# A change to a kernel

A Trainium2 kernel in raw Bass. Each change is traced through the code before it is run; then its result is given, and at the end why.

## The inputs

From the reference program:

~~~python
D_MODEL = 1024
BATCH = 1
SEQ = 256
DEPTH = 2
CTX_LEN = 256
GRID_W = 64
N_MOD = 9
D_FF = 2816
NORM_EPS = 1e-6
RWKV_HEAD = 64
D_RWKV = 3 * D_MODEL // 4
RWKV_HEADS = D_RWKV // RWKV_HEAD
DECAY_RANK = 64
ICLR_RANK = 64
GATE_RANK = 128
DECAY_SCALE = 0.606531
GN_EPS = 64e-5
D_FOURIER = D_MODEL // 4
FOURIER_GROUPS = 4
FOURIER_GROUP = D_FOURIER // FOURIER_GROUPS
D_A_IN = 3 * D_RWKV + DECAY_RANK + ICLR_RANK + GATE_RANK
D_EVEN_IN = D_A_IN + D_FOURIER
D_MIX_EVEN = D_RWKV + D_FOURIER
D_CONV = 3 * D_MODEL // 4
CONV_WIDTH = 31
POOL_WIDTHS = (2, 4, 8, 16)
D_POOL = D_MODEL // 4
POOL_GROUP = D_POOL // len(POOL_WIDTHS)
D_ODD_IN = 2 * D_CONV + D_POOL
D_MIX_ODD = D_CONV + D_POOL
HEAD_DIM = 64
ATTN_GROUPS = ((128, 1), (512, 4), (2048, 16))
N_GROUPS = len(ATTN_GROUPS)
HEADS_PER_GROUP = 6
N_ATTN_HEADS = N_GROUPS * HEADS_PER_GROUP
ATTN_WIDTH = N_ATTN_HEADS * HEAD_DIM
ATTN_OUT_WIDTH = HEADS_PER_GROUP * HEAD_DIM
NUM_BUCKETS = 32
MAX_DISTANCE = 2048
def setup_inputs(seed=0):
    out = dict(first_inputs(seed))
    for name, value in second_inputs(seed + 1).items():
        if name != "x":
            out[name + "_2"] = value
    return out
def setup_inputs(seed=0):
    import zlib
    import numpy as np
    out = dict(_drawn_inputs(seed))
    spreads = {}
    factors = {'ctx': 3.959,
     'c_ctx': 5.756,
     'e_k_k': 7.526,
     'e_gn_w': 7.342,
     'e_gn_b': 28.0,
     'o_conv_b': 8.0,
     'o_cnorm_g': 6.131,
     'o_pool_scale': 4.365,
     'rel_bias_2': 8.0,
     'b_in_2': 8.0}
    for name, (base, spread) in spreads.items():
        noise = np.random.default_rng([zlib.crc32(name.encode()), seed]).standard_normal(out[name].shape)
        drawn = base * np.exp(spread * noise) if base else spread * noise
        out[name] = __import__('jax').numpy.asarray(drawn.astype(out[name].dtype))
    for name, factor in factors.items():
        out[name] = (out[name] * factor).astype(out[name].dtype)
    return out
~~~

## The kernel

This version passes the check below. Parts that the changes do not touch are left out, as marked.

~~~python
from contextlib import ExitStack, contextmanager
import numpy as np
import concourse.bass as bass
from concourse import mybir
F32 = mybir.dt.float32
ALU = mybir.AluOpType
ACT = mybir.ActivationFunctionType
AX_X = mybir.AxisListType.X
P = 128
D = 1024
KD = D // P
SEQ = 256
DFF = 2816
KF = DFF // P
# ... lines 15 to 29 left out
RING = 4
# ... lines 31 to 67 left out
def place_stages():
    table, slot, group = {}, 0, 0
    for name, slots, per_group, cut, matrix, layer, col in STREAM:
        st = Stage()
        st.slots, st.per_group, st.cut, st.matrix, st.layer, st.col = slots, per_group, cut, matrix, layer, col
        st.first, st.group = slot, group
        table[name] = st
        slot, group = slot + slots, group + slots // per_group
    return table
ST = place_stages()
VEC = {}
# ... lines 79 to 83 left out
    VEC[_name] = (_at, _n)
    _at += _n
NVEC = _at
# ... lines 87 to 90 left out
    def step(self, name):
        engine = name.split(".")[0]
        assert name not in self.found, name
        self.count[engine] = self.count.get(engine, 0) + 1
        self.found[name] = [self.count[engine], 0]
        if engine in self.open:
            self.open[engine].append(name)
        return self.sems[engine], 1
    def past(self, name, i=0):
        if self.known is None:
            return self.sems[name.split(".")[0]], 1
        at, per = self.known[name]
        return self.sems[name.split(".")[0]], (at + per * i if per else at)
# ... lines 104 to 118 left out
        self.pos = (st.first + j) % RING
        self.turn = (st.first + j) // RING + i
        g = j // st.per_group
        self.group = st.group + g + (RING // st.per_group) * i
        self.par = (st.group + g) % 2
# ... lines 124 to 127 left out
def program(nc, A, known):
    S = Steps(known)
    step, past = S.step, S.past
    with ExitStack() as ctx:
        def sb(name, *shape):
            return ctx.enter_context(nc.sbuf_tensor(name, [P, *shape], F32))
# ... lines 134 to 138 left out
        vec = sb("vec", NVEC)
        mod = sb("mod", 2, NMOD, KD, 2)
        gain = sb("gain", 2, 3, KD, 2)
        gate = sb("gate", 2, 3, KD, 2)
        ones = sb("ones", P)
        blk = sb("blk", P)
        ident = sb("ident", P)
        rs = sb("rs", 2, SEQ)
# ... lines 147 to 152 stand in the diff
        cursor = [0]
        def take(*shape):
            n = int(np.prod(shape))
# ... lines 156 to 163 left out
        def V(name, k=0, n=1):
            at = VEC[name][0]
            if isinstance(k, int):
                return vec[:, at + k:at + k + n]
            return vec[:, bass.ds(k + at, n)]
# ... lines 169 to 174 left out
        landed = [sem(f"slot{k}_landed") for k in range(RING)]
        slots_used = sem("slots_used")
        psum_free = sem("psum_free")
# ... lines 178 to 208 left out
        def slots_flat(name):
            st = ST[name]
            for j in range(st.slots):
                s = Slot(st, 0, 0)
                s.i, s.l, s.n, s.key = 0, j, st.first + j, f"{name}_u{j}"
                s.pos, s.turn = (st.first + j) % RING, (st.first + j) // RING
                g = j // st.per_group
                s.group, s.par, s.item = st.group + g, (st.group + g) % 2, g
                s.opens, s.half = j % st.per_group == 0, j % st.per_group
                s.closes = s.half == st.per_group - 1
                yield s
        def hidden_tile(l):
            return l // 2 + 11 * (l % 2)
        def pairs_of(s, name):
            return (4, 0) if name.endswith("_gu") else (min(4, 11 - 4 * s.half), 4 * s.half)
        def quarter(s, i, n=4):
            return ring[:, s.pos, 512 * i:512 * i + n * P]
        def summed_at(s, name):
# ... lines 227 to 239 stand in the diff
        def updated(name, g):
            return ST[name].group + g + 3
        def squares_of(name):
            return (y[:, 0:2], 1) if name == "n1" else (squares.unsqueeze(1), 2)
        JOINED = ("rp", "out")
        PROJECTIONS = {"qk_a": (0, 0), "v_a": (9, None), "qk_r": (14, 18), "v_r": (22, None), "g_r": (30, 34), "gate": (38, 50), "rp": (46, None), "out": (54, None)}
        def stage_of(name):
# ... lines 247 to 253 stand in the diff
        def projection_sums(s, name):
            return (late_sums if name[0] == "g" or stage_of(name)[0] in JOINED else early_sums)[:, s.n % 2]
        def projection_quads(s, name):
            return (late_quads if name[0] == "g" else early_quads)[:, s.n % 2]
        def joined_slots(l):
            return [(s, f"{n}{l}") for n in JOINED for s in slots_flat(f"{n}{l}")]
# ... lines 260 to 327 left out
        hid1 = arena[:, 0:KF * SEQ].rearrange("p (k s t) -> p k s t", k=KF, s=1)
# ... lines 329 to 335 left out
        raw_shift = take(2)
# ... lines 337 to 345 left out
        qk_a = take(18, SEQ)
        v_a = take(2, 1280)
        qk_r = take(16, SEQ)
        v_r = take(2, 2048)
        g_r = take(16, SEQ)
        gates = take(16, SEQ)
        brow = take(1280 + 2048)
        raw_final = arena[:, cursor[0]:cursor[0] + KD * SEQ].rearrange("p (k t) -> p k t", k=KD)
        strip = take(18, SEQ)
        scratch_at = cursor[0]
        sc_sb = take(2, 3 * SEQ)
        pt_sb = take(6, P)
# ... lines 358 to 414 left out
        def landed_by(name, s):
            return 16 * (s.turn + 1)
# ... lines 417 to 524 left out
        def _(pe):
# ... lines 526 to 566 left out
            def idle_products(n):
                for _ in range(n):
                    mm(ps[:, 7, 0:P], ones[:], blk[:], start=True, stop=True)
            def sums_behind(name, segs=1):
                sq, tiles = squares_of(name)
                groups = KD // tiles
                def group(g):
                    pe.wait_ge(*past(f"act.{name}_sq{g}"))
# ... lines 575 to 587 left out
            def raw_slot(s, stage, name, out, weights, last_sums):
                raw = raw_of(name)
                cols = raw.shape[2]
                pe.wait_ge(landed[s.pos], landed_by(stage, s))
                pe.wait_ge(psum_free, s.group + 1)
# ... lines 593 to 602 left out
                last.then_inc(slots_used, 1)
# ... lines 604 to 606 left out
            def means_behind(name, stage):
                def group(g):
                    pe.wait_ge(psum_free, updated(stage, g))
# ... lines 610 to 613 left out
                def behind(g):
                    if g:
                        group(g - 1)
# ... lines 617 to 633 stand in the diff
                        continue
                    first_of = s.l == (1 if name in RAW_NORM else 0)
                    pairs, base = pairs_of(s, stage)
                    tile = (lambda k: hid1[:, k, 0]) if down else src
                    far = KF // 2 if down else 4
                    sums = hid_sums if down else in_sums
# ... lines 640 to 645 left out
                    pe.wait_ge(landed[s.pos], landed_by(stage, s))
                    if s.opens:
                        pe.wait_ge(psum_free, s.group + 1)
                    if down and s.group == ST[stage].group:
                        pe.wait_ge(*past(f"dve.{name}_hid{base + pairs - 1}"))
                    for number in (1, 2, 5, 7, 6, 3, 4):
                        if number == 5:
                            pe.wait_ge(weights_summed, summed_at(s, stage))
# ... lines 654 to 657 left out
                        for j in range(pairs):
                            if not down and first_of and number < 3:
                                pe.wait_ge(*past(f"act.{normed}_y{j + 4 * (number - 1)}"))
                            last = mm(out, weights[number][:, j * P:(j + 1) * P], inputs[number](base + j),
                                      start=(s.opens and j == 0 and number in (1, 5)), stop=(s.closes and j == pairs - 1),
                                      skip_group_check=True)
                        if down and s.closes and number == 6:
                            last.then_inc(*step(f"pe.{s.key}_{number}"))
                    last.then_inc(slots_used, 1)
# ... lines 667 to 805 left out
            def chunk_rhs(u, j):
# ... lines 807 to 819 left out
                for hd in range(2):
                    k0 = k_lat[:, g, hd, c, 0] if c < LAT else k_mix[:, g, hd, 0, c - LAT]
                    last = mm(ps[:, 2, half[hd]], k0, v_tok[:, t % 2, c, half[hd]], start=(hd == 0), stop=False,
                              skip_group_check=True)
                if j < 3:
                    last = mm(ps[:, 2, 256:384], k_tok[:, g, c], v_tok[:, t % 2, c], start=False, stop=False,
                              skip_group_check=True)
# ... lines 827 to 1074 left out
            linear("o_out", y1, SEQ, behind=sums_of["n5"])
            seven("f2_1", y1, "n5", sums_of["n6"])
            pe.wait_ge(two_in, 80)
            mm(ps[0:18, 5, :], sc_sb[0:32, 0, 512:530], sc_sb[0:32, 0, 0:512], start=True, stop=True) \
# ... lines 1079 to 1085 stand in the diff
                    early, late = slice(0, P), slice(P, SEQ)
                    weights = {1: quarter(s, 0), 2: quarter(s, 1), 4: quarter(s, 3), 5: sums[:, 0], 6: sums[:, 1],
                               7: sums[:, 2], 3: sums[:, 3]}
# ... lines 1089 to 1091 left out
                    for number in numbers:
                        if number == 1:
                            pe.wait_ge(landed[s.pos], landed_by(name, s))
                            pe.wait_ge(psum_free, s.group + 1)
# ... lines 1096 to 1099 left out
                        for j in range(4):
                            if base == "qk_a" and s.l == first_h and number < 3:
                                pe.wait_ge(*past(f"act.{normed}_y{j + 4 * (number - 1)}"))
# ... lines 1103 to 1105 left out
                    if numbers[-1] == 4:
                        last.then_inc(slots_used, 1)
# ... lines 1108 to 1179 left out
                for name in (f"qk_a{l}", f"v_a{l}"):
                    for s in slots_flat(name):
                        if l == 0 and name == "qk_a0" and s.l == 0:
# ... lines 1183 to 1188 stand in the diff
                    s, name = with_attention[i // 2]
                    projected(s, name, HALF[i % 2])
                    n_s, n_t, n_v = attention_at(i)
                    if n_s is not None:
                        scores(n_s)
                    if n_v is not None:
# ... lines 1195 to 1209 left out
                for s in slots_flat(f"ap{l}"):
                    pe.wait_ge(landed[s.pos], landed_by(f"ap{l}", s))
                    pe.wait_ge(psum_free, s.group + 1)
# ... lines 1213 to 1216 left out
                    last.then_inc(slots_used, 1)
                pe.wait_ge(*past(f"dve.yb{l}_{RET_H - 1}"))
                behind = means_behind(f"ln{l}0", f"out{l}")
                for s, name in joined_slots(l):
                    wide = name[:2] == "rp"
                    base, far, tile, given = (4 * s.half, 8, g_r, ret_sums) if wide else (0, 4, y[:, 0], mix_sums)
# ... lines 1223 to 1228 left out
                    pe.wait_ge(landed[s.pos], landed_by(name, s))
                    if s.opens:
                        pe.wait_ge(psum_free, s.group + 1)
                    for number in (1, 2, 5, 7, 6, 3, 4):
# ... lines 1233 to 1238 left out
                        for j in range(base, base + 4):
                            last = mm(quarters_bank(s)[:, REGION[number]], weights[number][:, (j - base) * P:(j - base + 1) * P],
                                      inputs[number](j), start=(s.opens and j == base and number in (1, 5)),
                                      stop=(s.closes and j == base + 3), skip_group_check=True)
                        if s.closes and number == 6:
                            last.then_inc(*step(f"pe.{s.key}_6"))
# ... lines 1245 to 1253 stand in the diff
            def square(name, g, segs=1):
                sq, tiles = squares_of(name)
                act.wait_ge(psum_free, updated(BEFORE[name], g))
                f(sq[:, :, tiles * g:tiles * g + tiles], h[:, 0:segs, tiles * g:tiles * g + tiles, :], ACT.Square) \
                    .then_inc(*step(f"act.{name}_sq{g}"))
            def raw(name, g):
# ... lines 1260 to 1262 left out
                last.then_inc(*step(f"act.{name}_raw{g}"))
            def shift_column(name):
                l, c = RAW_AT[name]
                f(raw_tiles[:, :, SEQ:SEQ + 1], mod[:, l, 3 * c, :, 0:1], ACT.Copy).then_inc(*step(f"act.{name}_raw_shift"))
            def norm(name, segs, l, idx, final=False):
# ... lines 1268 to 1270 left out
                for k in range(KD):
                    if name == "n0" and k == 0:
                        act.wait_ge(*past("pe.shifts"))
                        f(shift_rows[0:2], ps[0:2, 6:8, :].rearrange("p a b -> p (a b)"), ACT.Copy).then_inc(*step("act.shifts"))
                        act.wait_ge(*past("dve.n0_shift"))
                    act.wait_ge(*past(f"dve.{name}_y{k}"))
                    if final:
                        last = f(h[:, 0, k], y[:, 0, k], ACT.Copy)
                    else:
                        for sgm in range(segs):
                            last = f(y[:, sgm, k], y[:, sgm, k], ACT.Identity,
                                     bias=mod[:, l, 3 * idx, k, sgm:sgm + 1])
                    last.then_inc(*step(f"act.{name}_y{k}"))
            def seven(name, normed=None):
                for s, stage in seven_slots(name):
                    if stage.endswith("_gu"):
                        act.wait_ge(slots_used, s.n + 1)
                    elif s.closes:
                        act.wait_ge(*past(f"pe.{s.key}_6"))
                    else:
                        continue
# ... lines 1292 to 1298 stand in the diff
                        if s.item == 0 and normed != "n6":
                            shift_column(normed)
                        square(normed, s.item)
                        if s.item not in RAW_BY_DVE[normed]:
                            raw(normed, s.item)
                    if stage.endswith("_gu"):
                        act.wait_ge(*past(f"dve.{s.key}_gate"))
# ... lines 1306 to 1312 left out
            f(cond_k[:].rearrange("p a b -> p (a b)"), V("cond", 0, 2 * KD), ACT.Silu).then_inc(*step("act.cond_k"))
# ... lines 1314 to 1318 left out
            for s in slots_flat("f1_0_gu"):
                act.wait_ge(slots_used, s.n + 1)
                if s.l == 0:
                    f(sg[:, s.par], ps[:, 4 * s.par, :], ACT.Silu).then_inc(*step(f"act.{s.key}"))
                    continue
                f(wide_quads[:, s.par, 7], wide_bank(s)[:, 0], ACT.Copy).then_inc(*step(f"act.{s.key}_one"))
                act.wait_ge(*past(f"dve.{s.key}_gate"))
                f(sg[:, s.par], wide_quads[:, s.par, 2:4].rearrange("p a t -> p (a t)"), ACT.Silu).then_inc(*step(f"act.{s.key}"))
# ... lines 1327 to 1332 left out
            def fourier_copies():
                for c in range(LAT):
                    act.wait_ge(*past(f"pe.four_c{c}"))
                    f(four[:, c].rearrange("p a b -> p (a b)"), ps[:, 1 + c, :], ACT.Copy).then_inc(*step(f"act.four_c{c}"))
            def fourier_out():
                act.wait_ge(*past("pe.four_t"))
                f(y[:, 0, 6:8, :].rearrange("p a b -> p (a b)"), ps[:, 0, :], ACT.Copy).then_inc(*step("act.four_out"))
# ... lines 1340 to 1481 left out
            for n in range(CONV_PE):
# ... lines 1483 to 1486 left out
                f(u_sq[:, k], ps[:, CONV_BANKS[n], 0:SEQ], ACT.Square, bias=V("conv_b", k)).then_inc(*step(f"act.cn_sq{k}"))
# ... lines 1488 to 1490 left out
            f(rs[:, 0], ps[:, 4, 0:SEQ], ACT.Sqrt, bias=V("eps6"), scale=1.0 / RW).then_inc(*step("act.cn_std"))
# ... lines 1492 to 1505 left out
            act.dma_start(A["scratch"], dist_bias[0:18].unsqueeze(1).to_broadcast([18, P, 512])).then_inc(bias_out, 16)
            for l in range(2):
# ... lines 1508 to 1514 left out
                def weights_copy(n):
                    act.wait_ge(*past(f"pe.pt{l}_{n}"))
                    nb = 3 * (QT[n][1] + 1)
                    f(pt_sb.rearrange("p a b -> p (a b)")[:, 0:nb * P],
                      ps[:, 5:7, :].rearrange("p a b -> p (a b)")[:, SEQ:SEQ + nb * P], ACT.Copy).then_inc(*step(f"act.pt{l}_{n}"))
                def values_copy(n):
                    hd, qt = QT[n]
                    act.wait_ge(*past(f"pe.ya{l}_{n}"))
                    rows = slice((hd % 2) * 64, (hd % 2) * 64 + 64)
                    f(y_a[rows, hd // 2, qt * P:(qt + 1) * P], ps[rows, 7, n % 2 * P:(n % 2 + 1) * P], ACT.Copy) \
                        .then_inc(*step(f"act.ya{l}_{n}"))
                def first_product(s, name):
# ... lines 1527 to 1533 stand in the diff
                    act.dma_start(strip, strips).then_inc(strips_in, 16)
                qk_r_slots = list(slots_flat(f"qk_r{l}"))
                gate_slots = [(s, f"{n}{l}") for n in ("g_r", "gate") for s in slots_flat(f"{n}{l}")]
# ... lines 1537 to 1546 left out
                def center_values(hd):
                    cols = slice(512 * hd, 512 * hd + 512)
                    act.wait_ge(psum_free, ST[f"v_r{l}"].group + 2 * hd + 4)
# ... lines 1550 to 1554 left out
                    pair = slice(2 * hd, 2 * hd + 2)
                    f(v_off[:, pair], v_total[:, pair], ACT.Copy, scale=-1.0 / 512).then_inc(*step(f"act.v_off{l}_{hd}"))
# ... lines 1557 to 1561 left out
                for i in range(HALVES + 1):
# ... lines 1563 to 1567 left out
                    if i and i % 2 == 0:
                        at = i // 2 - 1
                        act.wait_ge(psum_free, ST[f"g_r{l}"].group + at + 3)
                        if at < 8:
                            f(g_r[:, 2 * at:2 * at + 2], g_r[:, 2 * at:2 * at + 2], ACT.Silu).then_inc(*step(f"act.g_r{l}_{at}"))
                        else:
                            pair = gates[:, 2 * at - 16:2 * at - 14]
                            f(pair, pair, ACT.Sigmoid).then_inc(*step(f"act.gate{l}_{at - 8}"))
                    if h_o is not None:
# ... lines 1577 to 1581 left out
                        f(o_sb.rearrange("p a b -> p (a b)"), ps[:, 5:7, :].rearrange("p a b -> p (a b)"), ACT.Copy) \
                            .then_inc(*step(f"act.o{l}_{h_o}"))
                    if h_v is not None:
                        act.wait_ge(*past(f"pe.ovar{l}_{h_v}"))
                        f(o_rs, ps[:, 7, SEQ:2 * SEQ], ACT.Sqrt, bias=V("eps5"), scale=1.0 / 512).then_inc(*step(f"act.ostd{l}_{h_v}"))
                def layer_norm(name, which):
# ... lines 1588 to 1593 stand in the diff
                        act.wait_ge(*past(f"dve.{name}_y{k}"))
                        f(h[:, 0, k], h[:, 0, k], ACT.Identity, bias=V("ln", (4 * l + 2 * which + 1) * KD + k)) \
                            .then_inc(*step(f"act.{name}_y{k}" if (l, which) != (1, 1) else f"act.final{k}"))
# ... lines 1597 to 1605 left out
        def _(v):
            tt, ts, stt = nc.vector.tensor_tensor, nc.vector.tensor_scalar, nc.vector.scalar_tensor_tensor
# ... lines 1608 to 1613 left out
            def raw(name, g):
                v.wait_ge(psum_free, updated(BEFORE[name], g))
                for k in (2 * g, 2 * g + 1):
                    last = ts(raw_of(name)[:, k, 0:SEQ], h[:, 0, k], raw_gain(name, k), None, ALU.mult)
                last.then_inc(*step(f"dve.{name}_raw{g}"))
            def last_raw(name):
                for g in RAW_BY_DVE[name]:
# ... lines 1621 to 1628 stand in the diff
                nc.vector.reciprocal(rs[:, 0:segs], rs[:, 0:segs]).then_inc(*step(f"dve.{name}_rstd"))
                v.wait_ge(*past(f"dve.{name}_rstd"))
                for k in range(KD):
                    for sgm in range(segs):
                        last = stt(y[:, sgm, k], h[:, sgm, k], gains(k, sgm), rs[:, sgm], ALU.mult, ALU.mult)
                    last.then_inc(*step(f"dve.{name}_y{k}"))
                    if k == 2 and behind_first:
                        behind_first()
            def projection_sum(s, name, part):
                both, less, own, rest = (projection_sums(s, name)[:, i] for i in range(4))
                if part == 0:
                    v.wait_ge(landed[s.pos], landed_by(name, s))
                    tt(both, quarter(s, 2), quarter(s, 3), ALU.add).then_inc(*step(f"dve.both_{s.key}"))
                    tt(own, quarter(s, 0), quarter(s, 2), ALU.subtract)
                elif part == 1:
                    v.wait_ge(*past(f"dve.both_{s.key}"))
                    tt(less, both, quarter(s, 0), ALU.subtract).then_inc(*step(f"dve.less_{s.key}"))
                else:
                    v.wait_ge(*past(f"dve.less_{s.key}"))
                    tt(rest, quarter(s, 1), less, ALU.subtract).then_inc(projection_summed, 1)
            def projection_slots(l):
                return [(s, f"{n}{l}") for n in PROJECTIONS if n not in JOINED for s in slots_flat(f"{n}{l}")]
            def whole_sum(s, name):
                for part in range(3):
                    projection_sum(s, name, part)
            def weight_sums(s, stage):
                n = pairs_of(s, stage)[0]
                v.wait_ge(landed[s.pos], landed_by(stage, s))
                both, less, own, rest = (w_sums[:, s.pos, i, 0:n * P] for i in range(4))
                tt(both, quarter(s, 2, n), quarter(s, 3, n), ALU.add).then_inc(*step(f"dve.both_{s.key}"))
                tt(own, quarter(s, 0, n), quarter(s, 2, n), ALU.subtract)
                v.wait_ge(*past(f"dve.both_{s.key}"))
                tt(less, both, quarter(s, 0, n), ALU.subtract).then_inc(*step(f"dve.less_{s.key}"))
            def last_sum(s, stage):
# ... lines 1663 to 1665 left out
                tt(rest, quarter(s, 1, n), less, ALU.subtract).then_inc(weights_summed, 1)
            def first_weight_sums(name, which=slice(0, 2)):
                for s, stage in seven_slots(name)[which]:
                    weight_sums(s, stage)
                    last_sum(s, stage)
            def input_sums(name, src):
                first, second = src[:, 0:4], src[:, 4:8]
                v.wait_ge(*past(f"act.{name[1]}_y3"))
                tt(in_sums[:, 0], first[:, :, P:], first[:, :, 0:P], ALU.subtract).then_inc(*step(f"dve.{name[0]}_in5"))
                v.wait_ge(*past(f"act.{name[1]}_y{KD - 1}"))
                tt(in_sums[:, 2], second[:, :, P:], first[:, :, P:], ALU.subtract).then_inc(*step(f"dve.{name[0]}_in7"))
# ... lines 1677 to 1680 left out
            def joined_tiles(s, used, closing, between=(), quad=None):
# ... lines 1682 to 1694 left out
                tt(quad[:, 3], quad[:, 6], banks[:, 6], ALU.add).then_inc(*step(f"dve.{s.key}_gate"))
# ... lines 1696 to 1698 left out
            def seven(name, src, normed, finish, following=None, raw_next=None):
                input_sums((name, normed), src)
                todo = seven_slots(name)
                gu = [s for s, stage in todo if stage.endswith("_gu")]
                def flat_quad(s, at):
                    return quads[:, s.par, at:at + 2].rearrange("p a t -> p (a t)")
                def hidden(s):
# ... lines 1706 to 1712 stand in the diff
                       ALU.mult).then_inc(*step(f"dve.{s.key}_hid"))
                def pair_sums(s, n):
                    j = s.l // 2
                    near, far = hid1[:, j, 0], hid1[:, j + 11, 0]
# ... lines 1717 to 1727 left out
                for n, (s, stage) in enumerate(todo):
                    ahead = todo[n + 2] if n + 2 < len(todo) else None
                    if s in gu:
                        before = gu[s.l - 1] if s.l else None
                        ends_pair = before is not None and before.l % 2 == 1
                        def first(before=before, ends_pair=ends_pair, ahead=ahead):
                            weight_sums(*ahead)
                            if before is not None:
                                hidden(before)
                            last_sum(*ahead)
                            if ends_pair:
                                pair_sums(before, 0)
# ... lines 1740 to 1746 stand in the diff
                        joined_tiles(s, (slots_used, s.n + 1), lambda: (psum_free, 1), [first] + rest)
                        if s is gu[-1]:
                            hidden(s)
# ... lines 1750 to 1757 left out
                    if s.closes:
                        joined_tiles(s, (slots_used, s.n + 1), lambda: step(f"dve.{s.key}_second"))
                        v.wait_ge(*past(f"dve.{s.key}_second"))
                        v.wait_ge(*past(f"dve.{s.key}_gate"))
# ... lines 1762 to 1764 left out
            def add_gated(name, segs, l, which, tiles, after_third):
                for s in slots(v, "dve", name):
# ... lines 1767 to 1772 left out
                    else:
                        v.wait_ge(slots_used, s.n + 1)
# ... lines 1775 to 2237 left out
            def projection_out(s, name, ahead):
                base, l = stage_of(name)
                bank, quad = quarters_bank(s), projection_quads(s, name)
                if base in ("v_a", "v_r"):
# ... lines 2242 to 2244 left out
                    v.wait_ge(slots_used, s.n + 1)
# ... lines 2246 to 2270 left out
                v.wait_ge(*past(f"dve.{s.key}_four"))
                tt(second, quad[:, 1:2].to_broadcast([P, 2, P]), bank[:, 4:6], ALU.add).then_inc(psum_free, 1)
                if ahead:
# ... lines 2274 to 2279 stand in the diff
                tt(h_sums[:, 2], second[:, :, P:], first[:, :, P:], ALU.subtract).then_inc(*step(f"dve.h{l}_in7"))
                v.wait_ge(*past(f"dve.h{l}_in5"))
                tt(h_sums[:, 1], second[:, :, P:], h_sums[:, 0], ALU.subtract).then_inc(*step(f"dve.h{l}_in6"))
                v.wait_ge(*past(f"dve.h{l}_in6"))
                tt(h_sums[:, 3], second[:, :, 0:P], h_sums[:, 1], ALU.subtract).then_inc(*step(f"dve.h{l}_in4"))
            tt(bias_step[:], vec[:, VEC["b_in"][0] + 1:VEC["b_in"][0] + 132:2], vec[:, VEC["b_in"][0]:VEC["b_in"][0] + 132:2],
               ALU.subtract).then_inc(*step("dve.bias_step"))
            v.wait_ge(*past("dve.bias_step"))
            for l in range(2):
                todo = projection_slots(l)
# ... lines 2290 to 2304 stand in the diff
                    if n == 9:
                        v.wait_ge(brow_in, 16 * (l + 1))
                        rows = brow[:, 0:1280].rearrange("p (n m t) -> p n m t", n=5, m=2)
# ... lines 2308 to 2312 left out
                def score(n):
# ... lines 2314 to 2317 left out
                    bias = strip.rearrange("p (g x) t -> p g x t", g=3)[:, :, hd, SEQ - width:]
# ... lines 2319 to 2321 left out
                    stt(view, src, 0.125, bias, ALU.mult, ALU.add).then_inc(*step(f"dve.s{l}_{n}"))
# ... lines 2323 to 2328 left out
                def weights_of(n):
# ... lines 2330 to 2334 left out
                    ts(view, view, a_rl[:, n % 2:n % 2 + 1], None, ALU.mult).then_inc(*step(f"dve.p{l}_{n}"))
                def rotate(n):
                    pair = qk_r[:, 2 * n:2 * n + 2]
# ... lines 2338 to 2347 left out
                    tt(pair[:, 1], rot_b[:, 0], rot_a[:, 1], ALU.add).then_inc(*step(f"dve.rot{l}_{n}"))
# ... lines 2349 to 2383 left out
                for i in range(HALVES):
# ... lines 2385 to 2389 left out
                    if h_n is not None:
# ... lines 2391 to 2393 left out
                        tt(o_sb, o_sb, o_rs.unsqueeze(1).to_broadcast([P, 4, SEQ]), ALU.mult).then_inc(*step(f"dve.on{l}_{h_n}"))
# ... lines 2395 to 2410 left out
                for s in slots_flat(f"ap{l}"):
                    whole_sum(*joined[s.l])
                    v.wait_ge(slots_used, s.n + 1)
# ... lines 2414 to 2417 left out
                for n, (s, name) in enumerate(joined):
                    ahead = joined[n + 2] if n + 2 < len(joined) else None
                    rp = name[:2] == "rp"
                    if not s.closes:
                        v.wait_ge(slots_used, s.n + 1)
                        if ahead:
# ... lines 2424 to 2430 stand in the diff
                    if rp:
                        joined_tiles(s, (slots_used, s.n + 1), lambda: (psum_free, 1), parts, quad)
                        v.wait_ge(psum_free, s.group + 3)
                        v.wait_ge(*past(f"dve.{s.key}_gate"))
                        tt(both, both, gates[:, 8 + 2 * s.item:10 + 2 * s.item], ALU.mult).then_inc(*step(f"dve.{s.key}_gated"))
                        v.wait_ge(*past(f"dve.{s.key}_gated"))
                        pair = y[:, 0, 2 * s.item:2 * s.item + 2]
                        tt(pair, pair, both, ALU.add).then_inc(*step(f"dve.mix{l}_{s.item}"))
# ... lines 2439 to 2444 left out
                    else:
                        joined_tiles(s, (slots_used, s.n + 1), lambda: step(f"dve.{s.key}_second"), parts, quad)
                        v.wait_ge(*past(f"dve.{s.key}_second"))
                        v.wait_ge(*past(f"dve.{s.key}_gate"))
                        scaled_sum(s.item, both)
                def layer_norm(name, which):
                    v.wait_ge(*past(f"pe.{name}_mean"))
# ... lines 2452 to 2465 stand in the diff
                v.wait_ge(psum_free, ST[f"fx_{l}_down"].group + 4 + 2)
                layer_norm(f"ln{l}1", 1)
# ... lines 2468 to 2474 left out
def _constants():
# ... lines 2476 to 2486 left out
    pair = np.stack([np.stack([s < t, s <= t]), np.stack([s > t, s >= t])]).astype(float)
# ... lines 2488 to 2520 left out
def _layout(x):
# ... lines 2522 to 2574 left out
    vec = np.zeros((P, NVEC), f)
# ... lines 2576 to 2584 left out
    put("conv_b", tiles(x["o_conv_b"]))
# ... lines 2586 to 2588 left out
    put("ln", np.concatenate([tiles(x[n + "_2"][l]) for l in range(2) for n in ("ln1_g", "ln1_b", "ln2_g", "ln2_b")], 1))
# ... lines 2590 to 2627 left out
~~~

## The check

Each version is built for the chip and then run in the instruction-level simulator with its race detector on. The run must end, and the outputs must be finite and agree with the reference within bounds. A version can fail by a data race, a semaphore race, a deadlock, NaN or inf, wrong values, a read of memory that it has not written, or a refusal by the build. The simulator fills memory that was never written with NaN and refuses most reads of bytes that still belong to an earlier tile.

## Change 1, to the kernel above

~~~diff
--- before.py
+++ after.py
@@ -147,6 +147,7 @@
         bias_step = sb("bias_step", 66)
         cond_k = sb("cond_k", KD, 2)
         sg = sb("sg", 2, 2 * SEQ)
+        raw_bias = sb("raw_bias", 2)
         arena_floats = 36500
         arena = sb("arena", arena_floats)
         ps = ctx.enter_context(nc.psum_tensor("ps", [P, 8, 512], F32))
@@ -227,13 +228,16 @@
             stage = name.rsplit("_", 1)[0]
             raw_before = sum(n in RAW_NORM for n in SEVEN[:SEVEN.index(stage) + 1])
             return 34 * SEVEN.index(stage) - raw_before + (22 if name.endswith("_down") else 0) + s.l + 1
-        RAW_NORM = {"f2_0": "n2", "f1_1": "n3", "f2_1": "n5"}
+        RAW_NORM = {"f2_0": "n2", "f1_1": "n3", "f2_1": "n5", "fx_0": "ln00", "fx_1": "ln10"}
+        RAW_LN = ("ln00", "ln01", "ln10")
         RAW_BY_DVE = {"n2": (2, 3), "n3": (3,), "n4": (3,), "n5": (3,), "n6": (3,)}
         RAW_AT = {"n2": (0, 2), "n3": (1, 0), "n4": (1, 1), "n5": (1, 2)}
         def raw_of(name):
             return raw_final if name == "n6" else raw_tiles
         def raw_gain(name, k):
             return V("final_g", k) if name == "n6" else gain[:, RAW_AT[name][0], RAW_AT[name][1], k, 0:1]
+        def raw_engine(k):
+            return "act" if k < 2 else "dve"
         def raw_ready(name, g):
             return f"dve.{name}_raw{g}" if g in RAW_BY_DVE[name] else f"act.{name}_raw{g}"
         BEFORE = {"n1": "f1_0_down", "n2": "e_out", "n3": "f2_0_down", "n4": "f1_1_down", "n5": "o_out", "n6": "f2_1_down"}
@@ -247,7 +251,7 @@
             return name[:-1], int(name[-1])
         def projected_at(s, name):
             base, l = stage_of(name)
-            return 58 * l - 1 + PROJECTIONS[base][0] + s.l + 1
+            return 57 * l - 1 + PROJECTIONS[base][0] + s.l + 1
         def bias_at(s, name):
             base, l = stage_of(name)
             return 66 * l + PROJECTIONS[base][1] + 2 * s.l
@@ -617,17 +621,38 @@
                     if g == 3:
                         group(g)
                 return behind
-            def variance(name):
+            def variance(name, idle=12):
                 for g in range(4):
                     pe.wait_ge(*past(f"act.{name}_sq{g}"))
                     for k in (2 * g, 2 * g + 1):
                         last = mm(ps[:, 5, 0:SEQ], ones[:], h[:, 0, k], start=(k == 0), stop=(k == KD - 1))
                 last.then_inc(*step(f"pe.{name}_var"))
-                idle_products(12)
+                idle_products(idle)
+            def ln_raw_slot(s, stage, name):
+                l, which = int(name[2]), int(name[3])
+                weight = lambda m, k: quarter(s, 2 * m + k // 4)[:, k % 4 * P:(k % 4 + 1) * P]
+                pe.wait_ge(landed[s.pos], landed_by(stage, s))
+                for m in range(2):
+                    for k in range(KD):
+                        last = mm(ps[:, 6, m:m + 1], weight(m, k), V("ln", (4 * l + 2 * which + 1) * KD + k),
+                                  start=(m == 0 and k == 0), stop=(k == KD - 1), skip_group_check=True)
+                last.then_inc(*step(f"pe.{name}_bias"))
+                pe.wait_ge(psum_free, s.group + 1)
+                for m in range(2):
+                    for k in range(KD):
+                        if m == 0 and k == 4:
+                            variance(name, 0)
+                        if m == 0:
+                            pe.wait_ge(*past(f"{raw_engine(k)}.{name}_raw{k}"))
+                        last = mm(ps[:, 2 * s.par + m, 0:SEQ], weight(m, k), y[:, 0, k], start=(k == 0), stop=(k == KD - 1))
+                last.then_inc(slots_used, 1)
             REGION = {1: 0, 2: 1, 6: 2, 7: 3, 4: 4, 5: 5, 3: 6}
             def seven(name, src, normed, behind):
                 for s, stage in seven_slots(name):
                     down = stage.endswith("_down")
+                    if normed in RAW_LN and not down and s.l == 0:
+                        ln_raw_slot(s, stage, normed)
+                        continue
                     if name in RAW_NORM and not down and s.l == 0:
                         raw_slot(s, stage, normed, lambda m: ps[:, 2 * s.par + m], lambda m, k: quarter(s, 2 * m + k // 4)[:, k % 4 * P:(k % 4 + 1) * P],
                                  {4: (0, 1, 2), 6: (3,)} if normed == "n2" else {6: (3,)})
@@ -1079,7 +1104,7 @@
                 .then_inc(*step("pe.dist"))
             for l in range(2):
                 normed = "n6" if l == 0 else "ln01"
-                first_h = 1 if l == 0 else 0
+                first_h = 1
                 def projected(s, name, numbers):
                     base, _ = stage_of(name)
                     sums = projection_sums(s, name)
@@ -1183,6 +1208,9 @@
                             raw_slot(s, name, "n6", lambda m: ps[:, 2 * s.par + m],
                                      lambda m, k: quarter(s, 2 * m + k // 4)[:, k % 4 * P:(k % 4 + 1) * P], {6: (3,)})
                             continue
+                        if l == 1 and name == "qk_a1" and s.l == 0:
+                            ln_raw_slot(s, name, "ln01")
+                            continue
                         projected(s, name, HALF[0] + HALF[1])
                 with_attention = [(s, f"{n}{l}") for n in ("qk_r", "v_r") for s in slots_flat(f"{n}{l}")]
                 for i in range(HALVES):
@@ -1245,9 +1273,9 @@
                     last.then_inc(slots_used, 1)
                     if s.closes and not wide:
                         behind(s.item)
-                variance(f"ln{l}0")
                 seven(f"fx_{l}", h1, f"ln{l}0", means_behind(f"ln{l}1", f"fx_{l}_down"))
-                variance(f"ln{l}1")
+                if l == 1:
+                    variance("ln11")
         @block.scalar
         def _(act):
             f = nc.scalar.activation
@@ -1292,7 +1320,7 @@
                     if name in RAW_NORM and stage.endswith("_gu") and s.l == 0:
                         act.wait_ge(*past(f"dve.{s.key}_gate"))
                         f(sg[:, s.par, 0:SEQ], quads[:, s.par, 2:4].rearrange("p a t -> p (a t)"), ACT.Silu,
-                          bias=raw_shift[:, 0:1]).then_inc(*step(f"act.{s.key}"))
+                          bias=(raw_bias if name[:2] == "fx" else raw_shift)[:, 0:1]).then_inc(*step(f"act.{s.key}"))
                         continue
                     f(quads[:, s.par, 7], ps[:, 2 * s.par, 0:P], ACT.Copy).then_inc(*step(f"act.{s.key}_one"))
                     if normed and stage.endswith("_down"):
@@ -1527,7 +1555,7 @@
                     act.wait_ge(slots_used, s.n + 1)
                     f(projection_quads(s, name)[:, 3], quarters_bank(s)[:, 0], ACT.Identity, bias=V("b_in", bias_at(s, name))) \
                         .then_inc(*step(f"act.{s.key}_one"))
-                for s in list(slots_flat(f"qk_a{l}"))[1 - l:]:
+                for s in list(slots_flat(f"qk_a{l}"))[1:]:
                     first_product(s, f"qk_a{l}")
                 if l == 0:
                     act.wait_ge(bias_out, 16)
@@ -1588,6 +1616,11 @@
                     for g in range(4):
                         act.wait_ge(*past(f"dve.{name}_cen{g}"))
                         f(h[:, 0, 2 * g:2 * g + 2], y[:, 0, 2 * g:2 * g + 2], ACT.Square).then_inc(*step(f"act.{name}_sq{g}"))
+                        if g == 0 and name in RAW_LN:
+                            act.wait_ge(*past(f"act.{name}_sq0"))
+                            for k in (0, 1):
+                                f(y[:, 0, k], y[:, 0, k], ACT.Copy, scale=V("ln", (4 * l + 2 * which) * KD + k)) \
+                                    .then_inc(*step(f"act.{name}_raw{k}"))
                     act.wait_ge(*past(f"pe.{name}_var"))
                     f(rs[:, 0], ps[:, 5, 0:SEQ], ACT.Sqrt, bias=V("eps5"), scale=1.0 / D).then_inc(*step(f"act.{name}_std"))
                     for k in range(KD):
@@ -1621,8 +1654,10 @@
                     raw(name, g)
             def raw_out(s, gate_tile, up_tile, gate_ps, up_ps, columns):
                 v.wait_ge(slots_used, s.n + 1)
-                tt(gate_tile, gate_ps[:, 0:SEQ], rs[:, 0], ALU.mult)
-                nc.vector.tensor_copy(raw_shift.unsqueeze(2), columns).then_inc(*step(f"dve.{s.key}_gate"))
+                last = tt(gate_tile, gate_ps[:, 0:SEQ], rs[:, 0], ALU.mult)
+                if columns is not None:
+                    last = nc.vector.tensor_copy(raw_shift.unsqueeze(2), columns)
+                last.then_inc(*step(f"dve.{s.key}_gate"))
                 return tt(up_tile, up_ps[:, 0:SEQ], rs[:, 0], ALU.mult)
             def norm(name, segs, gains, behind_first=None):
                 v.wait_ge(*past(f"act.{name}_std"))
@@ -1706,7 +1741,7 @@
                     v.wait_ge(*past(f"act.{s.key}"))
                     v.wait_ge(psum_free, s.group + 3)
                     if name in RAW_NORM and s.l == 0:
-                        stt(hid1[:, hidden_tile(0), 0], flat_quad(s, 0), raw_shift[:, 1:2], sg[:, s.par, 0:SEQ], ALU.add,
+                        stt(hid1[:, hidden_tile(0), 0], flat_quad(s, 0), (raw_bias if normed in RAW_LN else raw_shift)[:, 1:2], sg[:, s.par, 0:SEQ], ALU.add,
                             ALU.mult).then_inc(*step(f"dve.{s.key}_hid"))
                         return
                     tt(hid1[:, hidden_tile(s.l), 0], sg[:, s.par, 0:SEQ], quads[:, s.par, 0:2].rearrange("p a t -> p (a t)"),
@@ -1740,7 +1775,7 @@
                         rest = [(lambda part=part, before=before: pair_sums(before, part)) for part in (1, 2)] if ends_pair else []
                         if name in RAW_NORM and s.l == 0:
                             raw_out(s, flat_quad(s, 2), flat_quad(s, 0), ps[:, 2 * s.par], ps[:, 2 * s.par + 1],
-                                    ps[:, 2 * s.par:2 * s.par + 2, SEQ:SEQ + 1]).then_inc(psum_free, 1)
+                                    None if normed in RAW_LN else ps[:, 2 * s.par:2 * s.par + 2, SEQ:SEQ + 1]).then_inc(psum_free, 1)
                             weight_sums(*ahead)
                             last_sum(*ahead)
                             continue
@@ -2274,6 +2309,8 @@
                     projection_sum(*ahead, 2)
             def h_input_sums(l, normed):
                 first, second = h[:, 0, 0:4], h[:, 0, 4:8]
+                if normed in RAW_LN:
+                    v.wait_ge(slots_used, ST[f"qk_a{l}"].first + 1)
                 v.wait_ge(*past(f"act.{normed}_y3"))
                 tt(h_sums[:, 0], first[:, :, P:], first[:, :, 0:P], ALU.subtract).then_inc(*step(f"dve.h{l}_in5"))
                 v.wait_ge(*past(f"act.{normed}_y{KD - 1}"))
@@ -2290,15 +2327,18 @@
                 h_input_sums(l, "n6" if l == 0 else "ln01")
                 whole_sum(*todo[1])
                 for n in range(14):
-                    if l == 0 and n == 0:
+                    if n == 0:
                         s, name = todo[0]
                         pair = projection_quads(s, name)[:, 0:4].rearrange("p (m a) t -> p m (a t)", m=2)
                         v.wait_ge(slots_used, s.n + 1)
                         tt(pair, ps[:, 2 * s.par:2 * s.par + 2, 0:SEQ], rs[:, 0].unsqueeze(1).to_broadcast([P, 2, SEQ]), ALU.mult) \
-                            .then_inc(*step("dve.qk_first"))
-                        v.wait_ge(*past("dve.qk_first"))
+                            .then_inc(*step(f"dve.qk_first{l}"))
+                        v.wait_ge(*past(f"dve.qk_first{l}"))
                         for m in range(2):
-                            last = ts(qk_a[:, m], pair[:, m], V("b_in", m), None, ALU.add)
+                            if l:
+                                last = ts(qk_a[:, m], pair[:, m], V("b_in", 66 + m), raw_bias[:, m:m + 1], ALU.add, ALU.add)
+                            else:
+                                last = ts(qk_a[:, m], pair[:, m], V("b_in", m), None, ALU.add)
                         last.then_inc(psum_free, 1)
                         whole_sum(*todo[2])
                         continue
@@ -2424,7 +2464,7 @@
                             whole_sum(*ahead)
                         continue
                     if not rp and s.item == 3:
-                        first_weight_sums(f"fx_{l}")
+                        first_weight_sums(f"fx_{l}", slice(1, 2))
                     quad = join_quads[:, s.par]
                     both = quad[:, 0:4].rearrange("p (m a) t -> p m (a t)", m=2)
                     parts = [lambda part=part, ahead=ahead: projection_sum(*ahead, part) for part in range(3)] if ahead and not (rp and s.item == 3) else ()
@@ -2452,14 +2492,25 @@
                     for g in range(4):
                         stt(y[:, 0, 2 * g:2 * g + 2], ps[:, 4, 0:SEQ].unsqueeze(1).to_broadcast([P, 2, SEQ]), -1.0 / D,
                             h[:, 0, 2 * g:2 * g + 2], ALU.mult, ALU.add).then_inc(*step(f"dve.{name}_cen{g}"))
-                    if (l, which) == (0, 1):
-                        whole_sum(*projection_slots(1)[0])
+                    if name in RAW_LN:
+                        for k in range(2, KD):
+                            if k % 2 == 0:
+                                v.wait_ge(*past(f"act.{name}_sq{k // 2}"))
+                            ts(y[:, 0, k], y[:, 0, k], V("ln", (4 * l + 2 * which) * KD + k), None, ALU.mult) \
+                                .then_inc(*step(f"dve.{name}_raw{k}"))
+                        v.wait_ge(*past(f"pe.{name}_bias"))
+                        nc.vector.tensor_copy(raw_bias[:], ps[:, 6, 0:2]).then_inc(*step(f"dve.{name}_bias"))
                     v.wait_ge(*past(f"act.{name}_std"))
                     nc.vector.reciprocal(rs[:, 0], rs[:, 0]).then_inc(*step(f"dve.{name}_rstd"))
                     v.wait_ge(*past(f"dve.{name}_rstd"))
                     for k in range(KD):
-                        stt(h[:, 0, k], y[:, 0, k], V("ln", (4 * l + 2 * which) * KD + k), rs[:, 0], ALU.mult, ALU.mult) \
-                            .then_inc(*step(f"dve.{name}_y{k}"))
+                        if name in RAW_LN:
+                            if k < 2:
+                                v.wait_ge(*past(f"act.{name}_raw{k}"))
+                            tt(h[:, 0, k], y[:, 0, k], rs[:, 0], ALU.mult).then_inc(*step(f"dve.{name}_y{k}"))
+                        else:
+                            stt(h[:, 0, k], y[:, 0, k], V("ln", (4 * l + 2 * which) * KD + k), rs[:, 0], ALU.mult, ALU.mult) \
+                                .then_inc(*step(f"dve.{name}_y{k}"))
                 v.wait_ge(psum_free, released(f"fx_{l}_gu"))
                 layer_norm(f"ln{l}0", 0)
                 seven(f"fx_{l}", h[:, 0], f"ln{l}0", scaled_sum)
~~~

### Trace

1. The hunks, in order.
- `raw_bias`, 2 floats per partition, is new.
- `RAW_NORM` gains fx_0 and fx_1; `RAW_LN` and `raw_engine` are new.
- `projected_at` goes from 58*l to 57*l.
- PE: `variance(name, idle)` and `ln_raw_slot` (bank 6 columns 0:2, bank 5, banks 2*par+m). It serves fx slot 0 and qk_a1 slot 0, and `first_h` becomes 1. The standalone variances go, except ln11, which stays.
- ACT: silu bias from `raw_bias`; `first_product` skips slot 0 for both layers; y tiles 0 and 1 are scaled in place.
- DVE: `raw_out` without columns, `hidden` with `raw_bias`, a wait in `h_input_sums`, a raw branch at n == 0 for both layers, `first_weight_sums` on slot 1 only, and `layer_norm` with raw tiles 2..7, a bias copy and `tt(h, y, rs)`.

2. Algebra. The normal path is h = y·g·rs + b. The raw path forms W(g·y), multiplies by rs and adds W·b. The bias matmul reads `V("ln", (4 * l + 2 * which + 1) * KD + k)`, the same index as ACT's bias. The gain index is `(4*l+2*which)*KD+k`, as in the old `stt`. For RAW_LN, y already carries g, so `tt(h, y, rs)` and then ACT's bias give the same h. The weight lambda `quarter(s, 2*m + k//4)` equals the one that the older raw slots use. fx adds column 0 in silu and column 1 in `hidden`. qk_a1 adds b_in at 66+m, which matches `bias_at` for l=1 (66+0+m). Values agree.

3. Does the `weights_summed` count still match? For fx_0_gu slot 1 the target is 34i − (earlier raws + 1) + 1 + 1, one more than 34i − earlier raws. DVE no longer sums slot 0; `slice(1, 2)` sums slot 1 as the first increment of the stage. The raw branch then sums todo[2], and `ahead` continues. Down slots carry the same −1. It matches, given that SEVEN lists stages in execution order.

4. `projection_summed`. Layer 0 has 58 slots (out ends at 54+4) less one, so 57. Layer 1 slot 1 asks for 57−1+0+1+1 = 58. DVE dropped `whole_sum(*projection_slots(1)[0])`; `whole_sum(*todo[1])` is the 58th, and todo[2] the 59th, whose target is 59. The count closes.

5. In-place y scaling: can a square read a scaled tile, or the scaling precede it? ACT waits `act.{name}_sq0` before tiles 0 and 1. DVE waits `act sq{k//2}` at k=2, 4, 6 (sq1, sq2, sq3), and tiles 3, 5, 7 share those waits. Each sq waited on cen, so the centred write is also ordered. Tiles 0,1 and 2..7 are disjoint. DVE's `tt(h...)` waits act raw0 and raw1 for k<2; for k≥2 the wait on `dve.{name}_rstd` lies past its own raw writes on the same counter. No pair stays open.

6. h. ACT squares it into place and PE's variance reads it at k==4. DVE rewrites it only after rstd, which follows `act std`, which waits `pe.{name}_var`. Ordered.

7. Could the new order stop? PE in ln_raw_slot waits for landed, issues bias, waits psum_free, raw0 (ACT), raw1, raw2, raw3 (DVE), then sq0..sq3, var, raw4..raw7. ACT's sq and raw need only cen. DVE's raws need only sq; its next wait is `pe.{name}_bias`, issued before all the raw waits. DVE waits std afterwards, and std needs var, which PE reaches behind landed, psum_free, raw0 to raw3 and sq0 to sq3; ACT and DVE issue those raws and squares before they wait for var or std. For qk_a1, DVE's new wait for `slots_used` at first+1 needs raw0..7 and psum_free, whose earlier increments DVE has made before layer_norm (`psum_free` at down.group+4+2). No cycle. The ring load of slot 0 depends on earlier slots; its issuing lines are left out.

8. PSUM. Bias: m=0,k=0 has start; m=1 has none. The Trainium skill's PSUM page says the start clears the written bits of the whole bank in the quadrants, and a matmul without it overwrites where the bit is clear. Column 1 was not written by m=0 (output is one column). But the same page says bits are set per quadrant and column, so column 1 stays clear and m=1,k=0 overwrites. Correct sum in both. Variance uses bank 5 in the middle of an accumulation in bank 2*par+0, a different bank, so nothing is cleared.

9. Who else holds bank 6? The retention copies of `ps[:, 5:7]` and attention's pt copies come before; PE passes `dve.yb{l}_{RET_H - 1}` before the joined slots. Quarters regions span 7×128 floats, two banks, addressed by par, so 0..3. Mean is in bank 4, which DVE reads while PE writes 6. DVE reads bank 6 after `pe.bias`; PE's next write there, in attention or the next norm, follows waits on later DVE or ACT steps such as `act.ln01_y`. `idle_products` in bank 7 does not meet it. Closed.

10. `raw_bias` writers and readers. DVE writes it at ln00_bias. ACT reads after `dve.{s.key}_gate`, a later count. DVE's `stt` reads after `act.{s.key}`. For ln01, the `qk_first1` wait lies past the copy. Overwrite at ln01 follows the silu, since `hidden` waited for it. Both pointer scalars in the `ts` are fp32.

11. Does anything overwrite y while PE still reads it? The cen of the next norm is far later. `h_sums` placement is left out; the new wait on slots_used at first+1 orders its writes behind the PE reads even if it shares y. `in_sums` serves stages with src y1, so it should not share y, though its declaration is left out. The mixing writes into y follow later slots.

12. `raw_out` without columns: the gate step now hangs on the first tt, and silu reads `quads[2:4]`, which that tt wrote. The up product increments psum_free; `hidden` waits group+3. rs was waited for at rstd. Slot 0's skipped `_one` and `first_product` are matched by DVE's raw branches.

13. PE slot 1: `first_of` is `s.l == 1` through RAW_NORM, so it waits for act y tiles; in `projected`, `first_h` = 1 does the same. The h_sums waits sit in left-out lines 1096 to 1099; layer 0 already ran with first slot 1. Step names are unique: each variance name is reached once.

14. Legality: [P,1] fp32 moving operand, ACT Copy with a per-partition scale (the ScalarE page allows pointer scales), DVE copy out of PSUM with one PSUM input. `raw_bias` itself is 8 bytes per partition; the total cannot be formed.

15. The riskiest new access is PE reading y raw in slot 0 of qk_a1 while DVE goes on to `h_sums`; the `v.wait_ge(slots_used, ST[f"qk_a{l}"].first + 1)` closes it. Counts, banks and algebra agree, so the forecast is a pass, with residual doubt from left-out lines.

Verdict before the run: it passes the check (chance of passing: 83 in 100).

### Result

The version passed the check. It also gave the right result on a Trainium2 chip.

## Why change 1 passed

A near version failed with a data race:

~~~text
RaceCondition: Single-core race (core 0)
WRITE(y) without proper synchronization with prior op READ(y) which is PE instruction #11176, but this WRITE is only synchronized with PE instructions through #11171.
Prior Instruction I-14701 :  PE Matmult out=[dt.float32@ps_set+512:[[4096, 128], [1, 256]]] in=[dt.float32@y_set:[[4096, 128], [1, 256]], dt.float32@ring_set+1024:[[8192, 128], [1, 128]]] start_tensor_calc=True stop_tensor_calc=False tile_size=(128, 128) tile_position=(0, 0) 
[cut]
~~~

From that version to this one:

~~~diff
--- before.py
+++ after.py
@@ -148,4 +148,5 @@
         cond_k = sb("cond_k", KD, 2)
         sg = sb("sg", 2, 2 * SEQ)
+        raw_bias = sb("raw_bias", 2)
         arena_floats = 36500
         arena = sb("arena", arena_floats)
@@ -354,5 +355,4 @@
         gates = take(16, SEQ)
         brow = take(1280 + 2048)
-        raw_bias = vec[:, VEC["conv_b"][0]:VEC["conv_b"][0] + 2]
         raw_final = arena[:, cursor[0]:cursor[0] + KD * SEQ].rearrange("p (k t) -> p k t", k=KD)
         strip = take(18, SEQ)
@@ -2310,4 +2310,6 @@
             def h_input_sums(l, normed):
                 first, second = h[:, 0, 0:4], h[:, 0, 4:8]
+                if normed in RAW_LN:
+                    v.wait_ge(slots_used, ST[f"qk_a{l}"].first + 1)
                 v.wait_ge(*past(f"act.{normed}_y3"))
                 tt(h_sums[:, 0], first[:, :, P:], first[:, :, 0:P], ALU.subtract).then_inc(*step(f"dve.h{l}_in5"))
@@ -2498,5 +2500,5 @@
                                 .then_inc(*step(f"dve.{name}_raw{k}"))
                         v.wait_ge(*past(f"pe.{name}_bias"))
-                        nc.vector.tensor_copy(raw_bias, ps[:, 6, 0:2]).then_inc(*step(f"dve.{name}_bias"))
+                        nc.vector.tensor_copy(raw_bias[:], ps[:, 6, 0:2]).then_inc(*step(f"dve.{name}_bias"))
                     v.wait_ge(*past(f"act.{name}_std"))
                     nc.vector.reciprocal(rs[:, 0], rs[:, 0]).then_inc(*step(f"dve.{name}_rstd"))
~~~

The riskiest point is `ln_raw_slot` for `qk_a1`. PE reads `y[:, 0, k]` for `m` = 0, then again for `m` = 1, and its last product carries `slots_used`. DVE meanwhile passes `layer_norm`. Its wait on `act.{name}_std` covers PE only through `pe.{name}_var`, which `variance(name, 0)` places before `m` = 0, `k` = 4.

In this version `v.wait_ge(slots_used, ST[f"qk_a{l}"].first + 1)` stands before the first write of `h_sums`, so both passes over y are finished.

The near version lacked that wait. Its message names a PE read of y at its base, a ring offset of 1024 and an output at ps+512. The code gives 512 * 2 for quarter 2, and bank 1 for `par` 0: this is `m` = 1, `k` = 0. After the last variance product come four products (`k` = 4 to 7) and then this one. If the variance ends at #11171, this is #11176, exactly the two numbers in the message. The message does not print the writing instruction; likely it is a tensor operation of `h_input_sums`, with `h_sums` laid over y, a declaration left out.

The rule is the message's: a write needs synchronization with the prior PE read. The move of `raw_bias` out of `vec` does not touch this pair.

The trace in hindsight. The forecast was right. Steps 11 and 15 decided it: they named DVE going on to `h_sums` while PE reads y, and the added wait on `slots_used`. Recounted: 57 projection sums before layer 1, target 58 for slot 1, 59 for slot 2; `weights_summed` for slot 1 is one above the earlier total; the columns of bank 6 behave as step 8 says. Step 11 left open whether `h_sums` shares y; the near run's race on y makes that likely. It also rested on unseen declarations for `in_sums`, and step 9 on the unseen `quarters_bank` and later writers of bank 6; step 7 left the ring loads unseen. The clean run settles those doubts for the checker, and the chip run gave the right result.

To carry over. When a matmul pass starts reading a buffer that used to be free by then, check the next writer of those bytes, aliases included, against the last product of the pass; a wait reached through a product in the middle of it covers only the part before.
